# A change to a kernel

A Trainium2 kernel in raw Bass. Each change is traced through the code before it is run; then its result is given, and at the end why.

## The inputs

From the reference program:

~~~python
D_MODEL = 1024
BATCH = 1
SEQ = 128
DEPTH = 2
DEC_BATCH = 1
DEC_SEQ = 128
PAST_LEN = 128
GRID_W = 64
EPS = 1e-6
MIN_GATE = 1e-30
ROPE_BASE = 10000.0
Q_BLOCK = 128
H_DA = 8
DA_QK = 32
DA_V = 64
H_RET = 4
RET_DK = 64
RET_DV = 64
RET_CHUNK = 64
H_HG = 4
HG_DK = 64
HG_DV = 64
HG_CHUNK = 16
D_DA_QK = H_DA * 2 * DA_QK
D_DA_V = H_DA * DA_V
D_RET_QK = H_RET * RET_DK
D_RET_V = H_RET * RET_DV
D_HG_K = H_HG * HG_DK
D_HG_V = H_HG * HG_DV
IN_SPLITS = (D_DA_QK, D_DA_QK, D_DA_V,
             D_RET_QK, D_RET_QK, D_RET_V, D_RET_V,
             D_HG_K, D_HG_K, D_HG_K, D_HG_V, D_HG_V)
D_IN = 2 * D_DA_QK + D_DA_V + 2 * D_RET_QK + 2 * D_RET_V + 3 * D_HG_K + 2 * D_HG_V
D_MIX = D_DA_V + D_RET_V + D_HG_V
N_EXPERTS = 16
N_GROUPS = 4
EXPERTS_PER_GROUP = 4
TOP_K = 2
D_EXPERT = 512
MASKED_SCORE = -2.0
kernel_name = "hybrid_diffusion_prefix_step"
~~~

The reference program's inputs, by name, type and shape:

~~~text
x_prompt: float32 [1, 128, 1024]
x_sample: float32 [1, 128, 1024]
cache_k: float32 [1, 2, 128, 8, 2, 32]
cache_v: float32 [1, 2, 128, 8, 64]
state_ret: float32 [1, 2, 2, 4, 64, 64]
state_hgrn: float32 [1, 2, 2, 4, 64, 64]
c: float32 [1, 1024]
c_ctx: float32 [1024]
w_in: float32 [2, 1024, 3840]
w_out: float32 [2, 1024, 1024]
w_ada: float32 [2, 1024, 6144]
b_ada: float32 [2, 6144]
norm_mix: float32 [2, 1024]
norm_ffn: float32 [2, 1024]
da_qnorm: float32 [2, 32]
da_knorm: float32 [2, 32]
da_lambda: float32 [2, 4, 32]
da_subln: float32 [2, 64]
ret_decay: float32 [2, 2, 4]
ret_norm: float32 [2, 64]
hg_lb: float32 [2, 256]
hg_norm: float32 [2, 64]
w_router: float32 [1024, 16]
router_bias: float32 [16]
w_gate: float32 [2, 16, 1024, 512]
w_up: float32 [2, 16, 1024, 512]
w_down: float32 [2, 16, 512, 1024]
~~~

## The kernel

This version passes the check below. Parts that the changes do not touch are left out, as marked.

~~~python
import itertools
import math
from contextlib import ExitStack
import numpy as np
import concourse.bass as bass
from concourse import mybir
from concourse.alu_op_type import AluOpType as ALU
P = 128
D = 1024
KC = D // P
L = 2
NG = 2
D_IN = 3840
NH, DQ, DV = 8, 32, 64
HR, DR = 4, 64
# ... lines 16 to 23 left out
KH = KC // 2
BLK = 512
# ... lines 26 to 31 left out
T_Q, T_K, T_V, T_RV, T_RG, T_GI, T_GG = 0, 512, 1024, 1536, 1792, 2048, 2304
T_OF = {"a": T_Q, "b": T_K, "v": T_V, "s": T_RV, "i": T_GI}
N_TOK = 2560
LN_LOW = 2.0 ** -60
GRID_W = 64
def host_constants():
# ... lines 38 to 53 left out
    at = [(32 * (2 * a + h), g) for h in range(2) for a in range(2) for g in range(NG)]
    c["pickm"] = np.stack([t == row + g for row, g in at], 1)
    at = [(32 * j, g) for j in range(4) for g in range(NG)]
    c["pickg"] = np.stack([(t == row + g) | (t == row + NG) for row, g in at], 1)
    rows = P // GRID_W
# ... lines 59 to 98 left out
class Counts:
# ... lines 100 to 102 left out
        self.last = None
# ... lines 104 to 112 left out
    def before(self, sem, l=None):
        return self.value(sem, f"L{self.l if l is None else l}", 0)
    def of(self, *label, l=None):
        return self.sem(self.find(label, l)[0])
    def at(self, *label, l=None):
        return self.value(*self.find(label, l))
    def makes(self, *label):
        self.last = (label[0], *self.led.made(label[0], label))
        return self.sem(label[0])
    def last_value(self):
        return self.value(*self.last)
    def claim(self, b):
        where, n = self.led.made(f"bank{b}_claim")
        t = self.led.totals
        for w in SECTIONS:
            t[(f"bank{b}_free", w)] = t.get((f"bank{b}_full", w), 0)
        return self.value(f"bank{b}_free", where, n - 1)
    def fills(self, b, *label):
        self.led.made(f"bank{b}_full", label)
        return self.sem(f"bank{b}_full")
    def freed(self, read, *label):
        sem, where, n = self.find(read)
        sem = sem.replace("_full", "_free")
        if label:
            self.led.found[((where, self.led.turn) if where[0] == "T" else where, *label)] = (sem, where, n)
        self.last = (sem, where, n)
        return self.sem(sem)
    def bank(self, *read):
        return int(self.find(read)[0][4])
# ... lines 142 to 147 left out
def build(nc, io, known, final=False):
# ... lines 149 to 155 left out
    with ExitStack() as ctx:
        sems = {}
        def S(name):
            if name not in sems:
                sems[name] = ctx.enter_context(nc.semaphore(name))
            return sems[name]
        def sb(name, *shape):
            return ctx.enter_context(nc.sbuf_tensor(name, [P, *shape], f32))
        ps = ctx.enter_context(nc.psum_tensor("ps", [P, 8, BLK], f32))
        ring = sb("ring", RING, KH, BLK)
        x = sb("x", NG, D)
        proj = sb("proj", NG, N_TOK)
        xs = sb("xs", NG, D)
        hnT = sb("hnT", KC, NG * P)
# ... lines 170 to 207 left out
        kd = sb("kd", 2, HR, 2 * DR)
        qT, kTs, cT = sb("qT", NG, 4, P), sb("kT", 4, P), sb("cT", 4, 2, P)
        eP = sb("eP", 2, 4 * BLK)
        wT = sb("wT", 2, 2 * BLK)
        rqT, rkT = sb("rqT", 2, NG * P), sb("rkT", 2, NG * P)
# ... lines 213 to 226 left out
        rows = xs[:].rearrange("p g (k q) -> p g k q", k=KC)
        gbuf1 = xy[:].rearrange("p a h t -> p a (h t)")
        gbuf2 = eP[:].rearrange("p a n -> p (a n)")[:, 0:NG * D].rearrange("p (g n) -> p g n", g=NG)
        swish_of = {"gg": sq[:, 0:BLK].rearrange("p (g n) -> p g n", g=NG), "rg": sq[:, BLK:D].rearrange("p (g n) -> p g n", g=NG)}
# ... lines 231 to 238 left out
        def by_k(s, n):
            return flat_slot(s)[:, 0:KH * n].rearrange("p (k n) -> p k n", n=n)
        def tok(g):
            return slice(g * P, (g + 1) * P)
# ... lines 243 to 252 left out
        def eslot(g, p):
            return 0 if g == 0 else 1 - p
# ... lines 255 to 270 left out
        def _(sp):
# ... lines 272 to 276 left out
            def load(dst_cols, src, s=None):
# ... lines 278 to 285 left out
                sp.dma_start(dst_cols(s), src).then_inc(S(f"slot{s}_loaded"), 16)
# ... lines 287 to 334 left out
        def _(pe):
            c = Counts(led, S)
            led.where = "start"
            n_slots, n_tr, owed = [0], [0], []
# ... lines 339 to 341 left out
            def pay(ins):
                if owed:
                    ins.then_inc(S(f"slot{owed.pop(0)}_used"), 1)
# ... lines 345 to 351 left out
            def sweep(out, lhs, rhs, n, free_group=False):
                for k in range(n):
                    last = mm(out, lhs(k), rhs(k), start=(k == 0), stop=(k == n - 1), skip_group_check=free_group)
                    if k < n - 1:
                        pay(last)
                return last
            def step_pattern(i, d):
                return C["tri"][:, (2 * i + d) * P:(2 * i + d + 1) * P]
            def bank_of_transposes(label, sources, b=None):
                if b is None:
                    b = (0, 3)[n_tr[0] % 2]
                    n_tr[0] += 1
                pe.wait_ge(S(f"bank{b}_free"), c.claim(b))
                for i, src in enumerate(sources):
                    last = nc.tensor.transpose(ps[:, b, i * P:(i + 1) * P], src, C["ident"][:])
# ... lines 367 to 378 stand in the diff
            def claim_for_norm():
                b = (0, 3)[n_tr[0] % 2]
                n_tr[0] += 1
                pe.wait_ge(S(f"bank{b}_free"), c.claim(b))
                return b
            def normalized(stage, factors, ahead=(None, None), first=None):
                for g in range(NG):
                    xv = x[:, g].rearrange("p (k q) -> p k q", k=KC)
                    for h in range(2):
# ... lines 388 to 392 left out
                            pe.wait_ge(c.of(factors, g), c.at(factors, g))
                        for k in range(KH):
                            last = mm(ps[:, b, k * P:(k + 1) * P], xv[:, KH * h + k, :], diag[:, g, :], start=True, stop=True)
                            if k < KH - 1:
                                pay(last)
                        last.then_inc(c.fills(b, stage + "T", g, h), 1)
# ... lines 399 to 407 stand in the diff
            ada_done = [0, 0]
            def ada_step(l, what, k):
                b = 1
                if k == 0:
                    pe.wait_ge(S(f"bank{b}_free"), c.claim(b))
                s = slot()
                cols = ring[:, s].rearrange("p k n -> p (k n)")
                for j in range(4):
                    last = mm(ps[32 * j:32 * j + 32, b, :], silT[:, k, :], cols[:, j * BLK:(j + 1) * BLK], start=(k == 0), stop=(k == KC - 1))
                    if not (k == KC - 1 and j == 3):
                        pay(last)
                owed.append(s)
                if k == KC - 1:
                    last.then_inc(c.fills(b, "ada", l, what), 1)
# ... lines 422 to 426 left out
            for l in range(L):
                c.l = l
                led.where = f"L{l}"
                def modulation_by_feature(l, norm, b=0):
                    pe.wait_ge(c.of("modX", l, norm), c.at("modX", l, norm))
                    pe.wait_ge(S(f"bank{b}_free"), c.claim(b))
                    for k in range(KC):
                        at, h = P * (k % KH), k // KH
                        last = mm(ps[:, b, 4 * k:4 * k + 4], modX[:, at:at + P], C["pickm"][:, 4 * h:4 * h + 4], start=True, stop=True)
                        if k < KC - 1:
                            pay(last)
                    last.then_inc(c.fills(b, "modT", l, norm), 1)
# ... lines 439 to 460 left out
                turn_of_banks = itertools.cycle((2, 3, 0))
                def next_bank():
                    b = next(turn_of_banks)
                    pe.wait_ge(S(f"bank{b}_free"), c.claim(b))
                    return b
                def by_head(name, p, ss):
# ... lines 467 to 475 left out
                    last.then_inc(c.fills(b, "projP", name, p), 1)
                    if p:
                        owed.extend(ss)
                def by_head_and_group(name, p, ss):
# ... lines 480 to 482 left out
                    for g in range(NG):
                        for hl in range(2):
                            h = 2 * p + hl
                            for k in range(KC):
                                if not hl and not k % KH:
                                    wait_for_input(g, k // KH)
# ... lines 489 to 493 left out
                    last.then_inc(c.fills(b, "projP", name, p), 1)
                def queries_by_head_pair(ss):
# ... lines 496 to 501 left out
                    last.then_inc(c.fills(b, "projP", "q"), 1)
                    owed.extend(ss)
                def by_head_pair(a, hp, ss, b=None):
# ... lines 505 to 510 left out
                    if hp:
                        last.then_inc(c.fills(b, "projP", "r", a), 1)
# ... lines 513 to 515 left out
                def by_token(name, g, half, ss, b=None):
# ... lines 517 to 521 left out
                    if half:
                        last.then_inc(c.fills(b, "projP", name, g), 1)
# ... lines 524 to 526 left out
                def diagonal(g):
                    pe.wait_ge(c.of("hq"), c.at("hq"))
                    b = 4 + 2 * g
                    pe.wait_ge(S(f"bank{b}_free"), c.claim(b))
                    for h in range(HR):
                        last = mm(ps[:, b, h * P:(h + 1) * P], X[:, h, tok(g)], Y[:, h, tok(g)], start=True, stop=True)
                    last.then_inc(c.fills(b, "hD", g), 1)
                def level(g, lv):
                    b = 4 + 2 * g
                    for r in range(2):
                        pe.wait_ge(S(f"bank{b + r}_free"), c.claim(b + r))
# ... lines 538 to 561 left out
                def hg_keys():
                    pe.wait_ge(c.of("hM", 0), c.at("hM", 0))
                    bank_of_transposes(("hkd",), [F[:, h, tok(0)] for h in range(HR)], next(turn_of_banks))
                def end_state(i, name, vals):
                    b = next_bank()
                    pe.wait_ge(c.of(name + "kdS"), c.at(name + "kdS"))
                    for h in range(HR):
                        last = mm(ps[:, b, h * DR:(h + 1) * DR], kd[:, i, h, :], proj[:, 0, vals + h * DR:vals + (h + 1) * DR], start=True, stop=True)
                    last.then_inc(c.fills(b, name + "state"), 1)
# ... lines 571 to 574 left out
                def da_scores(g, p):
                    nk, nm = 1 + g, 4 // (1 + g)
                    for j in range(4):
                        pe.wait_ge(S(f"bank{4 + j}_free"), c.claim(4 + j))
                    pe.wait_ge(c.of("qT", g), c.at("qT", g))
                    pe.wait_ge(c.of("kT", g), c.at("kT", g))
                    if g:
                        pe.wait_ge(c.of("kTc", g), c.at("kTc", g))
                    for mi in range(nm):
                        m = p * nm + mi
                        for j in range(4):
# ... lines 586 to 588 left out
                            if mi == nm - 1:
                                last.then_inc(c.fills(4 + j, "score", g, p, j), 1)
# ... lines 591 to 596 left out
                def da_values(g, p):
                    s, n = eslot(g, p), 8 // (1 + g)
                    pe.wait_ge(c.of("projS", "v", g), c.at("projS", "v", g))
                    b = next_bank()
                    for i in range(2):
                        if c.of("wT", g, p, i) is not S(f"bank{b}_free"):
                            pe.wait_ge(c.of("wT", g, p, i), c.at("wT", g, p, i))
# ... lines 604 to 608 left out
                    last.then_inc(c.fills(b, "dao", g, p), 1)
                def ret_scores(g):
                    for hl in range(2):
                        pe.wait_ge(S(f"bank{4 + 2 * g + hl}_free"), c.claim(4 + 2 * g + hl))
                    pe.wait_ge(c.of("projS", "r", 0), c.at("projS", "r", 0))
                    pe.wait_ge(c.of("projS", "r", 1), c.at("projS", "r", 1))
                    for hp in range(2):
                        for hl in range(2):
                            q = slice(64 * hl, 64 * hl + 64)
                            last = mm(ps[:, 4 + 2 * g + hl, hp * P:(hp + 1) * P], rkT[q, hp, tok(g)], rqT[q, hp, tok(g)], start=True, stop=True)
                            if hp:
                                last.then_inc(c.fills(4 + 2 * g + hl, "rS", g, hl), 1)
                def ret_values(g):
                    pe.wait_ge(c.of("projS", "s", g), c.at("projS", "s", g))
# ... lines 623 to 632 left out
                    last.then_inc(c.fills(b, "ro", g), 1)
# ... lines 634 to 637 left out
                def ada_behind(name):
                    ada_steps(ADA_BEHIND[l]["fqabirvs".index(name)])
# ... lines 640 to 687 left out
                ada_behind("r")
                hg_values(1)
                bank_of_transposes(("ctxkT", 1), [ctxk[:, m * P:(m + 1) * P] for m in range(4)], next(turn_of_banks))
                ss = open_block("v")
                b = by_token("v", 0, 0, ss)
                da_scores(1, 0)
                by_token("v", 0, 1, ss, b)
                hg_keys()
                da_weights(0, 0)
                b = by_token("v", 1, 0, ss)
# ... lines 698 to 705 stand in the diff
                ret_scores(0)
# ... lines 707 to 714 stand in the diff
                ret_values(0)
                by_token("s", 1, 1, ss, b)
# ... lines 717 to 737 stand in the diff
                    normalized("hn2", "xn2", (None, lambda b: stream_zeros(b, 3)))
                pe.wait_ge(c.of("zeroed"), c.at("zeroed"))
                for b in range(4, 8):
                    pe.wait_ge(S(f"bank{b}_free"), c.claim(b))
                    mm(ps[:, b, :], zeros[:, 0:P], zeros[:, 0:BLK], start=True, stop=False, skip_group_check=True)
                pe.wait_ge(S("bank2_free"), c.claim(2))
                for g in range(NG):
                    if g:
                        next_layers(1)
                    copied_group("hn2", g)
                    last = sweep(ps[0:NE, 2, tok(g)], lambda k: wrt[:, k, :], lambda k: hnT[:, k, tok(g)], KC)
                last.then_inc(c.fills(2, "router"), 1)
                pe.wait_ge(S("bank2_free"), c.claim(2))
                pe.wait_ge(c.of("rexp"), c.at("rexp"))
                for g in range(NG):
                    last = mm(ps[:, 2, g * NE:(g + 1) * NE], rexpT[:, tok(g)], C["ident"][0:NE, 0:NE], start=True, stop=True)
                last.then_inc(c.fills(2, "routerT"), 1)
# ... lines 755 to 762 left out
                pe.wait_ge(S("bank2_free"), c.claim(2))
# ... lines 764 to 771 left out
                last.then_inc(c.fills(2, "ahead"), 1)
# ... lines 773 to 777 left out
                pe.wait_ge(S("bank0_free"), c.claim(0))
                stream_zeros(0, 5)
                mm(ps[:, 0, :], zeros[:, 0:P], zeros[:, 0:BLK], start=True, stop=True).then_inc(c.fills(0, "idle"), 1)
                mm(ps[:, 0, :], zeros[:, 0:P], zeros[:, 0:BLK], start=True, stop=True).then_inc(S("bank0_free"), 1)
                pe.wait_ge(S("rounds"), l + 2)
                c.cum[l + 1] = count_of_rounds(pe, l + 1)
                with pe.Fori(c.cum[l], c.cum[l + 1]) as r:
# ... lines 785 to 787 left out
                    def gather(t):
                        led.turn = t
                        pe.wait_ge(c.of("seat", 0), c.at("seat", 0))
                        for half in range(2):
                            pe.wait_ge(S(f"bank{half}_free"), c.claim(half))
# ... lines 793 to 797 left out
                            last.then_inc(c.fills(half, "xT", half), 1)
# ... lines 799 to 805 left out
                    for t in range(TURNS):
                        led.turn = t
                        for i in range(2):
                            pe.wait_ge(S(f"bank{2 + i}_free"), c.claim(2 + i))
# ... lines 810 to 820 left out
                            last.then_inc(c.fills(2 + i, "gu", i), 1)
# ... lines 822 to 834 left out
                        for h in range(2):
                            pe.wait_ge(S(f"bank{2 + h}_free"), c.claim(2 + h))
                        for half in range(2):
                            pair = [slot(8 + 2 * half + e) for e in range(2)]
                            rows_of = [flat_slot(s).rearrange("p (k n) -> p k n", k=KE // 2) for s in pair]
                            for h in range(2):
# ... lines 841 to 848 left out
                                if half:
                                    last.then_inc(c.fills(2 + h, "yP", h), 1)
# ... lines 851 to 857 left out
                for b in range(4, 8):
                    last = mm(ps[:, b, :], zeros[:, 0:P], zeros[:, 0:BLK], start=False, stop=True, skip_group_check=True)
                    last.then_inc(c.fills(b, "y", b - 4), 1)
            assert not owed
        @block.vector
        def _(dve):
# ... lines 864 to 867 left out
            def st(ins, *label):
                ins.then_inc(c.makes(*(label or (step[0],))), 1)
                dve.wait_ge(S(c.last[0]), c.last_value())
# ... lines 871 to 887 left out
            for l in range(L):
# ... lines 889 to 891 left out
                def normed(stage):
                    for g in range(NG):
                        dve.wait_ge(c.of(stage + "r", g), c.at(stage + "r", g))
                        st(ts(diag[:, g], C["ident"][:], stat[:, g, 2:3], None, ALU.mult), stage, g)
                def modulation_by_feature(l, norm):
                    dve.wait_ge(c.of("modT", l, norm), c.at("modT", l, norm))
                    b = c.bank("modT", l, norm)
                    both = modTs[:, l, 2 * norm:2 * norm + 2]
                    tt(both.rearrange("p a k g -> p k a g"), ps[:, b, 0:2 * KC * NG].rearrange("p (k a g) -> p k a g", a=2, g=NG),
                       badaTs[:, l, 2 * norm:2 * norm + 2].rearrange("p a (k o) -> p k a o", o=1).broadcast_to([P, KC, 2, NG]), ALU.add).then_inc(c.freed(("modT", l, norm)), 1)
                    dve.wait_ge(S(c.last[0]), c.last_value())
                    st(stt(out=modTs[:, l, 2 * norm + 1], in0=modTs[:, l, 2 * norm + 1], scalar=1.0, in1=nrmTs[:, l, norm].rearrange("p (k o) -> p k o", o=1).broadcast_to([P, KC, NG]), op0=ALU.add, op1=ALU.mult), "modS", l, norm)
                normed("xn1")
                def shifted(stage, a):
                    if c.l or a:
                        dve.wait_ge(c.of("modS", l, a, l=l - (a == 0)), c.at("modS", l, a, l=l - (a == 0)))
                    for g, h in ((0, 0), (0, 1), (1, 0)):
                        dve.wait_ge(c.of(stage + "T", g, h), c.at(stage + "T", g, h))
# ... lines 910 to 913 left out
                        ins.then_inc(c.freed((stage + "T", g, h), stage + "S", g, h), 1)
                        dve.wait_ge(S(c.last[0]), c.last_value())
                if l == 0:
                    for h in range(2):
                        dve.wait_ge(c.of("hn1T", 0, h), c.at("hn1T", 0, h))
                        b = c.bank("hn1T", 0, h)
                        v.tensor_copy(hnT[:, KH * h:KH * (h + 1), 0:P], ps[:, b].rearrange("p (k t) -> p k t", k=KH)).then_inc(c.freed(("hn1T", 0, h)), 1)
                        dve.wait_ge(S(c.last[0]), c.last_value())
# ... lines 922 to 927 left out
                    for k in range(KC):
                        ins = ts(hnT[:, k, 0:P], hnT[:, k, 0:P], modT[:, 1, k, 0:1], modT[:, 0, k, 0:1], ALU.mult, ALU.add)
                        if k % KH == KH - 1:
                            ins.then_inc(c.makes("hn1S0", k // KH), 1)
# ... lines 932 to 969 left out
                def gates(p):
                    E, R = e2[:, p], F[:, 2 * p:2 * p + 2, :].rearrange("p h t -> p (h t)")
                    dve.wait_ge(c.of("projP", "f", p), c.at("projP", "f", p))
                    b = c.bank("projP", "f", p)
                    ts(E, ps[:, b], -80.0, None, ALU.max).then_inc(c.freed(("projP", "f", p), "zc", p), 1)
                    dve.wait_ge(S(c.last[0]), c.last_value())
# ... lines 976 to 987 left out
                def queries():
                    E = e2[:, 0]
                    dve.wait_ge(c.of("qe"), c.at("qe"))
                    b = c.bank("projP", "q")
                    st(ts(E, E, 1.0, None, ALU.add))
                    st(v.reciprocal(E, E))
                    for to, at in ((Y, 0), (X, 64)):
                        for hl in range(2):
                            q = slice(64 * hl, 64 * hl + 64)
                            ins = tt(to[at:at + 64].rearrange("p (hp hl) t -> p hl hp t", hl=2)[:, hl], dhd(ps[q, b]), dhd(E[q]), ALU.mult)
                            if to is X and hl:
                                ins.then_inc(c.freed(("projP", "q"), "hq"), 1)
                                dve.wait_ge(S(c.last[0]), c.last_value())
                            else:
                                st(ins)
                def swish(name, col, groups=range(NG)):
                    for g in groups:
                        e = swish_of[name][:, g]
                        dve.wait_ge(c.of(name, g), c.at(name, g))
                        st(ts(e, e, 1.0, None, ALU.add))
# ... lines 1008 to 1017 stand in the diff
                    b = c.bank("hD", g)
                    st(tt(X[64:128, :, tok(g)], X[64:128, :, tok(g)], F[64:128, :, tok(g)], ALU.mult), "hX", g, 0)
                    tt(A[:, g], ps[:, b].rearrange("p (h t) -> p h t", h=HR), C["ident"][:].rearrange("p (o t) -> p o t", o=1).broadcast_to([P, HR, P]), ALU.mult).then_inc(c.freed(("hD", g)), 1)
                    dve.wait_ge(S(c.last[0]), c.last_value())
                def level(g, lv):
                    n, b = NLV - lv, 1 << lv
                    for r in range(2):
                        dve.wait_ge(c.of("hS", g, lv, r), c.at("hS", g, lv, r))
                    keep = half_blocks(X[:, :, tok(g)], lv, 0)
# ... lines 1027 to 1029 left out
                    for r in range(2):
                        bank = 4 + 2 * g + r
# ... lines 1032 to 1034 left out
                        v.copy_predicated(out=half_blocks(A[:, g], lv, 1 - r), mask=mask, data=ps[:, bank, 0:256].rearrange("p (h n b) -> p h n b", h=HR, b=b)).then_inc(c.freed(("hS", g, lv, r), *lab), 1)
                        dve.wait_ge(S(c.last[0]), c.last_value())
# ... lines 1037 to 1043 left out
                def squares_of_maps(g):
                    dve.wait_ge(c.of("projS", "a", g), c.at("projS", "a", g))
                    dve.wait_ge(c.of("projS", "b", g), c.at("projS", "b", g))
# ... lines 1047 to 1066 left out
                def group_norm(read, n, w, g, at, base):
# ... lines 1068 to 1074 left out
                    tt(out, ps[:, b, 0:m].rearrange("p (h d) -> p h d", h=n), sums.rearrange("p (h o) -> p h o", o=1).broadcast_to([P, n, 64]), ALU.mult).then_inc(c.freed(read), 1)
                    dve.wait_ge(S(c.last[0]), c.last_value())
# ... lines 1077 to 1086 left out
                def query_columns(g):
                    dve.wait_ge(c.of("daqT", g), c.at("daqT", g))
                    v.tensor_copy(qT[:, g], ps[:, c.bank("daqT", g)].rearrange("p (m t) -> p m t", m=4)).then_inc(c.freed(("daqT", g), "qT", g), 1)
                    dve.wait_ge(S(c.last[0]), c.last_value())
# ... lines 1091 to 1113 left out
                def ret_decayed(g):
                    for hl in range(2):
# ... lines 1116 to 1118 left out
                        tt(pick(rA[:, g]), ps[:, 4 + 2 * g + hl, 0:256].rearrange("p (h t) -> p h t", h=2), pick(decT[:]), ALU.mult).then_inc(c.freed(("rS", g, hl), *lab), 1)
                        dve.wait_ge(S(c.last[0]), c.last_value())
# ... lines 1121 to 1128 left out
                for lv in range(NLV):
                    if lv == 2:
                        evac_block("b")
                    if lv == 6:
                        evac_block("i")
# ... lines 1134 to 1138 left out
                        normed_maps(0)
                    if lv == 4:
                        squares_of_maps(1)
                    if lv == 5:
                        normed_maps(1)
                merged(0)
# ... lines 1145 to 1152 stand in the diff
                query_columns(1)
                differences(0, 0)
# ... lines 1155 to 1190 stand in the diff
                        dve.wait_ge(c.of("gate1"), c.at("gate1"))
                        dve.wait_ge(c.of("out", n, g), c.at("out", n, g))
                        tt(t1[:, 0:256], ps[:, 4 + 2 * (n % 2) + g, 0:256], gbuf1[:, g, sl], ALU.mult).then_inc(c.freed(("out", n, g)), 1)
                        dve.wait_ge(S(c.last[0]), c.last_value())
                        lab = ("x1", g) if n == 3 else ()
                        st(tt(x[:, g, sl], x[:, g, sl], t1[:, 0:256], ALU.add), *lab)
# ... lines 1197 to 1201 left out
                ts(rt[:, 3].rearrange("p g e -> p (g e)"), ps[:, 2, 0:NG * NE], 1.0, None, ALU.add).then_inc(c.freed(("routerT",)), 1)
                dve.wait_ge(S(c.last[0]), c.last_value())
# ... lines 1204 to 1237 left out
                red(need[:, 0:1], ps[:, 2, 2 * NE:3 * NE], ALU.max).then_inc(c.freed(("ahead",)), 1)
                dve.wait_ge(S(c.last[0]), c.last_value())
# ... lines 1240 to 1244 left out
                def at(a, g, t):
                    return a[:, g, t * 2:t * 2 + 2].rearrange("p (e o) -> p e o", o=1).broadcast_to([P, 2, SLOTS])
# ... lines 1247 to 1252 left out
                with dve.Fori(c.cum[l], c.cum[l + 1]) as r:
# ... lines 1254 to 1256 left out
                    for t in range(TURNS):
# ... lines 1258 to 1274 left out
                        tt(gs, ps[:, 2], ge, ALU.mult).then_inc(c.freed(("gu", 0)), 1)
                        dve.wait_ge(S(c.last[0]), c.last_value())
                        dve.wait_ge(c.of("gu", 1), c.at("gu", 1))
                        tt(act, ps[:, 3], gs, ALU.mult).then_inc(c.freed(("gu", 1), "act"), 1)
                        dve.wait_ge(S(c.last[0]), c.last_value())
                        dve.wait_ge(c.of("seatT"), c.at("seatT"))
                        v.tensor_copy(seatT, ps[:, 1, 0:NG * P].rearrange("p (g s) -> p g s", g=NG)).then_inc(c.freed(("seatT",), "seatTs"), 1)
                        dve.wait_ge(S(c.last[0]), c.last_value())
                        dve.wait_ge(c.of("yP", 1), c.at("yP", 1))
                        v.tensor_copy(ys[:, 1], ps[:, 3]).then_inc(c.freed(("yP", 1), "ys", 1), 1)
                        dve.wait_ge(S(c.last[0]), c.last_value())
                step[0] = "dve_step"
                led.where = f"A{l}"
                for g in range(NG):
                    for h in range(2):
# ... lines 1290 to 1292 left out
                        tt(t1[:, 0:BLK], ps[:, 4 + 2 * g + h], gbuf2[:, g, sl], ALU.mult).then_inc(c.freed(("y", 2 * g + h)), 1)
                        dve.wait_ge(S(c.last[0]), c.last_value())
# ... lines 1295 to 1297 left out
        def _(acte):
            c = Counts(led, S)
            led.where = "start"
            def st(ins, *label):
                ins.then_inc(c.makes(*(label or (step[0],))), 1)
                acte.wait_ge(S(c.last[0]), c.last_value())
            act_ = nc.scalar.activation
            step = ["act_step"]
            def ex_(out, in_, scale=1.0, **k):
                return act_(out, in_, AF.Exp, scale=scale, **k)
# ... lines 1308 to 1311 left out
            def evac(read, out, *label, fn=None):
                acte.wait_ge(c.of(*read), c.at(*read))
                b = c.bank(*read)
                src = ps[:, b]
                (nc.scalar.copy(out, src) if fn is None else fn(src)).then_inc(c.freed(read, *label), 1)
                acte.wait_ge(S(c.last[0]), c.last_value())
# ... lines 1318 to 1325 left out
            for l in range(L):
# ... lines 1327 to 1337 left out
                def store(dst, src):
                    acte.dma_start(dst, src).then_inc(S("stored"), 16)
# ... lines 1340 to 1342 left out
                def modulation(l, what, norm):
                    if l and not norm:
                        acte.wait_ge(c.of("modT", 0, 1), c.at("modT", 0, 1))
                    evac(("ada", l, what), modX[:], "modX", l, norm)
                def shifted(stage, a):
                    acte.wait_ge(c.of("modS", l, a, l=l - (a == 0)), c.at("modS", l, a, l=l - (a == 0)))
                    for h in (1,):
                        acte.wait_ge(c.of(stage + "T", 1, h), c.at(stage + "T", 1, h))
# ... lines 1351 to 1354 left out
                        ins.then_inc(c.freed((stage + "T", 1, h), stage + "S", 1, h), 1)
                        acte.wait_ge(S(c.last[0]), c.last_value())
                if l == 0:
# ... lines 1358 to 1361 left out
                    for k in range(KC):
                        ins = act_(hnT[:, k, P:2 * P], hnT[:, k, P:2 * P], AF.Identity, bias=modT[:, 0, k, 1:2], scale=modT[:, 1, k, 1:2])
                        if k % KH == KH - 1:
                            ins.then_inc(c.makes("hn1S1", k // KH), 1)
# ... lines 1366 to 1373 left out
                def layer_constants():
# ... lines 1375 to 1384 left out
                    for d in range(2):
                        for h in range(HR):
                            lab = ("decT", 0) if (d and h == HR - 1) else ()
                            st(ex_(t1[:, h * P:(h + 1) * P] if d else decT[:, h], C["dist"][:, d * P:(d + 1) * P], rdec[:, d * HR + h:d * HR + h + 1]), *lab)
                    led.found[(led.where, "decT")] = led.found[(led.where, "decT", 0)]
                    for d in range(2):
                        for hp in range(2):
                            st(ex_(decin[:, d, hp], C["inpos"][:, d * P:(d + 1) * P], rdecH[:, d, hp:hp + 1]), "decin", 2 * d + hp)
                    led.found[(led.where, "decin")] = led.found[(led.where, "decin", 3)]
                    for d in range(2):
                        st(ex_(decend[:, :, d], rdec[:, d * HR:(d + 1) * HR], C["endpos"][:, d:d + 1]), "decend", d)
                    led.found[(led.where, "decend")] = led.found[(led.where, "decend", 1)]
                def evac_block(name):
                    evac(("projP", name, 1), proj[:, 1, T_OF[name]:T_OF[name] + BLK], "projS", name, 1)
                def swish(name, block_, col, groups=range(NG)):
# ... lines 1400 to 1412 stand in the diff
                    acte.wait_ge(c.of("nmax", g, p), c.at("nmax", g, p))
                    for j in range(4):
                        for mi in range(nm):
                            i = mi * 4 + j
                            ins = ex_(eP[:, s, i * nk * P:(i + 1) * nk * P], ps[:, 4 + j, mi * nk * P:(mi + 1) * nk * P], DQ ** -0.5, bias=neg[:, i:i + 1], accum_out=sums[:, i:i + 1])
                        lab = ("expd", g, p) if j == 3 else ()
                        ins.then_inc(c.freed(("score", g, p, j), *lab), 1)
                        acte.wait_ge(S(c.last[0]), c.last_value())
                def weights(g, p):
# ... lines 1422 to 1429 stand in the diff
                    evac(("projP", "r", a), None, "projS", "r", a, fn=lambda src: act_(to[:].rearrange("p h t -> p (h t)"), src, AF.Copy, scale=scale))
                for p in range(2):
                    acte.wait_ge(c.of("zc", p), c.at("zc", p))
                    st(ex_(e2[:, p], e2[:, p], -1.0), "ze", p)
                acte.wait_ge(c.of("projP", "q"), c.at("projP", "q"))
                acte.wait_ge(c.of("hk", 0), c.at("hk", 0))
                st(ex_(e2[:, 0], ps[:, c.bank("projP", "q")], -1.0), "qe", 0)
                led.found[(led.where, "qe")] = led.found[(led.where, "qe", 0)]
                layer_constants()
                evac_block("a")
                if l == 0:
                    gate_rows(0)
                evac_block("b")
                for g in range(NG):
                    acte.wait_ge(c.of("qkm", g), c.at("qkm", g))
                    rstd(g, slice(32, 64), DQ, ("qkr", g))
                evac_block("i")
                swish("gg", "i", T_GG)
                evac(("dakT", 0), kTs[:].rearrange("p m t -> p (m t)"), "kT", 0)
# ... lines 1449 to 1467 stand in the diff
                acte.wait_ge(c.of("projS", "v", 0), c.at("projS", "v", 0))
                store(ap["o_k"][0].rearrange("l t h r d -> t l (h r d)")[:, one(l)].rearrange("t l n -> t (l n)"), proj[:, 0, T_K:T_K + BLK])
                store(ap["o_v"][0].rearrange("l t h d -> t l (h d)")[:, one(l)].rearrange("t l n -> t (l n)"), proj[:, 0, T_V:T_V + BLK])
# ... lines 1471 to 1487 stand in the diff
                acte.wait_ge(c.of("stored"), c.at("stored"))
                for h in range(2):
                    for g in range(NG):
                        evac(("rows", g, h), xs[:, g, h * BLK:(h + 1) * BLK], "rowsS", g, h)
                if l + 1 < L:
                    gate_rows(l + 1)
                acte.wait_ge(S("rounds"), l + 2)
                c.cum[l + 1] = count_of_rounds(acte, l + 1)
                with acte.Fori(c.cum[l], c.cum[l + 1]) as r:
                    c.t = r
                    led.where = f"T{l}"
                    step[0] = "act_turn"
                    def gathered(t):
                        led.turn = t
                        for half in range(2):
                            evac(("xT", half), None, "xTs", half, fn=lambda src: nc.scalar.copy(xT[:, KH * half:KH * (half + 1), :], src.rearrange("p (k s) -> p k s", k=KH)))
# ... lines 1504 to 1523 left out
        def _(pool):
# ... lines 1525 to 1527 left out
            for name, lot in (("cond_dma", [(condT[:], ap["cond"])]),
                              ("begin_dma", [(x[:, 0], ap["x_prompt"][0]), (x[:, 1], ap["x_sample"][0]), (C["begin"][:], ap["begin"])]),
                              ("mod_dma", [(mods[:], ap["mods"])])):
                for dst, src in lot:
                    pool.dma_start(dst, src).then_inc(S(name), 16)
                led.made(name, (name,), 16 * len(lot))
            for l in range(L):
                c.l = l
                led.where = f"L{l}"
                if l:
                    for g in range(NG):
                        pool.wait_ge(c.of("mixed", g, l=l - 1), c.at("mixed", g, l=l - 1))
                loads = [(rowp[:], ap["rows"][one(l)].broadcast_to([P, N_ROW])), (ctx_[:], ap["ctx"][l]), (s0h[:], ap["s0h"][l])]
                for i in range(2):
# ... lines 1542 to 1548 stand in the diff
                for dst, src in loads:
                    pool.dma_start(dst, src).then_inc(S("params"), 16)
                led.made("params", ("params",), 16 * len(loads))
                if l:
                    pool.wait_ge(S("rounds"), l + 1)
                    c.cum[l] = count_of_rounds(pool, l)
                def put(ins, *label):
                    ins.then_inc(c.makes(*label), 1)
                    pool.wait_ge(S(c.last[0]), c.last_value())
# ... lines 1558 to 1576 left out
                for a in range(2):
                    for h in range(2):
                        row = 32 * (2 * a + h)
                        pool.dma_start(modG[row:row + NG, l], ap["b_ada"][one(l), (2 + 3 * a) * D + h * BLK:(2 + 3 * a) * D + (h + 1) * BLK].broadcast_to([NG, BLK]), accum_op=ALU.add).then_inc(S("bias"), 16)
                led.made("bias", ("bias",), 64)
                pool.wait_ge(c.of("bias"), c.at("bias"))
                for a in range(2):
                    for h in range(2):
                        row = 32 * (2 * a + h)
                        pool.dma_start(gates_out[l, a, :, h * BLK:(h + 1) * BLK], modG[row:row + NG, l]).then_inc(S("gates_out"), 16)
                led.made("gates_out", ("gates_out",), 64)
                pool.wait_ge(c.of("gates_out"), c.at("gates_out"))
                for a, (buf, name) in enumerate(((gbuf1, "gate1"), (gbuf2, "gate2"))):
# ... lines 1590 to 1592 left out
                    else:
                        for g in range(NG):
                            pool.wait_ge(c.of("mixed", g), c.at("mixed", g))
# ... lines 1596 to 1632 left out
def kernel(**inputs):
    import concourse.bacc as bacc
    from concourse.bass_utils import run_bass_kernel_spmd
    weights = laid_out(inputs)
# ... lines 1637 to 1655 left out
~~~

## The check

Each version is built for the chip and then run in the instruction-level simulator with its race detector on. The run must end, and the outputs must be finite and agree with the reference within bounds. A version can fail by a data race, a semaphore race, a deadlock, NaN or inf, wrong values, a read of memory that it has not written, or a refusal by the build. The simulator fills memory that was never written with NaN and refuses most reads of bytes that still belong to an earlier tile.

## Change 1, to the kernel above

~~~diff
--- before.py
+++ after.py
@@ -367,12 +367,11 @@
                     if i < len(sources) - 1:
                         pay(last)
                 last.then_inc(c.fills(b, *label), 1)
-            def transposed(stage, rows, groups):
-                for g in groups:
-                    pe.wait_ge(c.of(rows, g), c.at(rows, g))
-                    xv = xs[:, g].rearrange("p (k q) -> p k q", k=KC)
-                    for h in range(2):
-                        bank_of_transposes((stage + "T", g, h), [xv[:, 4 * h + k, :] for k in range(4)])
+            def transposed(stage, rows, g, banks=(None, None)):
+                pe.wait_ge(c.of(rows, g), c.at(rows, g))
+                xv = xs[:, g].rearrange("p (k q) -> p k q", k=KC)
+                for h in range(2):
+                    bank_of_transposes((stage + "T", g, h), [xv[:, 4 * h + k, :] for k in range(4)], banks[h])
             def stream_zeros(b, n):
                 for _ in range(n):
                     mm(ps[:, b, :], zeros[:, 0:P], zeros[:, 0:BLK], start=True, stop=True, skip_group_check=True)
@@ -399,9 +398,6 @@
             def copied_group(stage, g):
                 for h in range(2):
                     pe.wait_ge(c.of(stage + "S", g, h), c.at(stage + "S", g, h))
-            def copied(stage):
-                for g in range(NG):
-                    copied_group(stage, g)
             for b in range(8):
                 pe.sem_inc(c.makes(f"bank{b}_free"), 1)
             pe.wait_ge(c.of("silT"), c.at("silT"))
@@ -698,8 +694,8 @@
                 da_scores(1, 1)
                 by_token("v", 1, 1, ss, b)
                 da_weights(1, 0)
+                ada_behind("v")
                 end_state(1, "h", T_GI)
-                ada_behind("v")
                 da_values(0, 0)
                 ss = open_block("s")
                 b = by_token("s", 0, 0, ss)
@@ -707,8 +703,7 @@
                 ret_scores(1)
                 da_values(1, 0)
                 by_token("s", 0, 1, ss, b)
-                if not l:
-                    modulation_by_feature(l, 1, next(turn_of_banks))
+                modulation_by_feature(l, 1, next(turn_of_banks))
                 da_weights(1, 1)
                 bank_of_transposes(("rkd",), [rkT[:, hp, tok(0)] for hp in range(2)], next(turn_of_banks))
                 b = by_token("s", 1, 0, ss)
@@ -717,21 +712,25 @@
                 ada_behind("s")
                 da_values(1, 1)
                 ret_values(1)
+                transposed("mix", "mixed", 0, (6, 7))
                 ada_steps(len(LATER[l]))
                 end_state(0, "r", T_RV)
-                transposed("mix", "mixed", (0,))
-                if l:
-                    modulation_by_feature(l, 1, 2)
-                transposed("mix", "mixed", (1,))
-                copied("mix")
+                def out_of(n, g, ss):
+                    b = 4 + 2 * (n % 2) + g
+                    pe.wait_ge(S(f"bank{b}_free"), c.claim(b))
+                    last = sweep(ps[:, b, 0:256], lambda k: hnT[:, k, tok(g)], lambda k: by_k(ss[k // KH], 256)[:, k % KH, :], KC)
+                    last.then_inc(c.fills(b, "out", n, g), 1)
+                    if g:
+                        owed.extend(ss)
                 for n in range(4):
                     ss = [slot(), slot()]
-                    for g in range(NG):
-                        b = 4 + 2 * (n % 2) + g
-                        pe.wait_ge(S(f"bank{b}_free"), c.claim(b))
-                        last = sweep(ps[:, b, 0:256], lambda k: hnT[:, k, g * P:(g + 1) * P], lambda k: by_k(ss[k // KH], 256)[:, k % KH, :], KC)
-                        last.then_inc(c.fills(b, "out", n, g), 1)
-                    owed.extend(ss)
+                    if not n:
+                        copied_group("mix", 0)
+                    out_of(n, 0, ss)
+                    if not n:
+                        transposed("mix", "mixed", 1)
+                        copied_group("mix", 1)
+                    out_of(n, 1, ss)
                 if l + 1 < L:
                     normalized("hn2", "xn2", (lambda b: next_layers(2), lambda b: next_layers(1)))
                 else:
@@ -1008,10 +1007,20 @@
                         st(v.reciprocal(e, e))
                         here = proj[:, g, col:col + 256]
                         st(tt(here, here, e, ALU.mult), name + "S", g)
-                def evac_block(name):
-                    dve.wait_ge(c.of("projP", name, 0), c.at("projP", name, 0))
-                    b = c.bank("projP", name, 0)
-                    v.tensor_copy(proj[:, 0, T_OF[name]:T_OF[name] + BLK], ps[:, b]).then_inc(c.freed(("projP", name, 0), "projS", name, 0), 1)
+                def evac_block(name, g=0):
+                    dve.wait_ge(c.of("projP", name, g), c.at("projP", name, g))
+                    b = c.bank("projP", name, g)
+                    v.tensor_copy(proj[:, g, T_OF[name]:T_OF[name] + BLK], ps[:, b]).then_inc(c.freed(("projP", name, g), "projS", name, g), 1)
+                    dve.wait_ge(S(c.last[0]), c.last_value())
+                def weights(g, p):
+                    s = eslot(g, p)
+                    for i in range(2):
+                        dve.wait_ge(c.of("wPT", g, p, i), c.at("wPT", g, p, i))
+                        v.tensor_copy(wT[:, s, i * BLK:(i + 1) * BLK], ps[:, c.bank("wPT", g, p, i)]).then_inc(c.freed(("wPT", g, p, i), "wT", g, p, i), 1)
+                        dve.wait_ge(S(c.last[0]), c.last_value())
+                def hg_keys():
+                    dve.wait_ge(c.of("hkd"), c.at("hkd"))
+                    v.tensor_copy(kd[:, 1].rearrange("p h n -> p (h n)"), ps[:, c.bank("hkd")]).then_inc(c.freed(("hkd",), "hkdS"), 1)
                     dve.wait_ge(S(c.last[0]), c.last_value())
                 def diagonal(g):
                     dve.wait_ge(c.of("hD", g), c.at("hD", g))
@@ -1145,8 +1154,8 @@
                 merged(1)
                 st(v.memset(zero, 0.0), "zeroed", 0)
                 led.found[(led.where, "zeroed")] = led.found[(led.where, "zeroed", 0)]
+                query_columns(0)
                 rotated_maps(1)
-                query_columns(0)
                 swish("gg", T_GG)
                 maxima(0, 0)
                 gated_norm("ho", hnorm, 0, 28, 768, T_GG)
@@ -1155,36 +1164,37 @@
                 gated_norm("ho", hnorm, 1, 28, 768, T_GG)
                 maxima(1, 0)
                 evac_block("v")
+                hg_keys()
+                weights(0, 0)
                 differences(1, 0)
                 dve.wait_ge(c.of("projS", "r", 0), c.at("projS", "r", 0))
                 dve.wait_ge(c.of("decin"), c.at("decin"))
                 st(tt(rqi[:], rqT[:, :, tok(1)].rearrange("p (o h) t -> p o h t", o=1).broadcast_to([P, 2, 2, P]), decin[:], ALU.mult), "rqi", 1)
                 maxima(1, 1)
+                evac_block("v", 1)
+                weights(1, 0)
                 differences(1, 1)
                 da_norm(0, 0)
                 ret_decayed(0)
                 ret_decayed(1)
+                evac_block("s")
                 da_norm(1, 0)
-                evac_block("s")
-                if not l:
-                    modulation_by_feature(l, 1)
+                modulation_by_feature(l, 1)
                 dve.wait_ge(c.of("rkd"), c.at("rkd"))
                 dve.wait_ge(c.of("decend"), c.at("decend"))
                 tt(kd[:, 0].rearrange("p h (r d) -> p h r d", r=2), ps[:, c.bank("rkd"), 0:256].rearrange("p (h o d) -> p h o d", h=HR, o=1).broadcast_to([P, HR, 2, DR]), decend[:].rearrange("p h (r o) -> p h r o", o=1).broadcast_to([P, HR, 2, DR]), ALU.mult).then_inc(c.freed(("rkd",), "rkdS"), 1)
                 dve.wait_ge(S(c.last[0]), c.last_value())
                 swish("rg", T_RG, (0,))
                 gated_norm("ro", rnorm, 0, 24, 512, T_RG, "mixed", 0)
+                swish("rg", T_RG, (1,))
+                def mixed_columns(g):
+                    dve.wait_ge(c.of("mixT", g, 0), c.at("mixT", g, 0))
+                    v.tensor_copy(hnT[:, 0:KH, tok(g)], ps[:, c.bank("mixT", g, 0)].rearrange("p (k t) -> p k t", k=KH)).then_inc(c.freed(("mixT", g, 0), "mixS", g, 0), 1)
+                    dve.wait_ge(S(c.last[0]), c.last_value())
                 da_norm(1, 1)
-                swish("rg", T_RG, (1,))
+                mixed_columns(0)
                 gated_norm("ro", rnorm, 1, 24, 512, T_RG, "mixed", 1)
-                if l:
-                    modulation_by_feature(l, 1)
-                for g in range(1):
-                    for h in range(2):
-                        dve.wait_ge(c.of("mixT", g, h), c.at("mixT", g, h))
-                        b = c.bank("mixT", g, h)
-                        v.tensor_copy(hnT[:, 4 * h:4 * h + 4, g * P:(g + 1) * P], ps[:, b].rearrange("p (k t) -> p k t", k=4)).then_inc(c.freed(("mixT", g, h), "mixS", g, h), 1)
-                        dve.wait_ge(S(c.last[0]), c.last_value())
+                mixed_columns(1)
                 for n in range(4):
                     for g in range(NG):
                         sl = slice(n * 256, (n + 1) * 256)
@@ -1400,13 +1410,19 @@
                     for g in groups:
                         acte.wait_ge(c.of("projS", block_, g), c.at("projS", block_, g))
                         st(ex_(swish_of[name][:, g], proj[:, g, col:col + 256], -1.0), name, g)
-                def squares_of(n, at, name, g, *rest):
+                def mixed_columns(g):
+                    evac(("mixT", g, 1), None, "mixS", g, 1, fn=lambda src: nc.scalar.copy(hnT[:, KH:KC, tok(g)], src.rearrange("p (k t) -> p k t", k=KH)))
+                def squares_begun(n, name, g, *rest):
                     read = (name, g, *rest)
                     acte.wait_ge(c.of(*read), c.at(*read))
                     b = c.bank(*read)
                     st(act_(nsq[:, 0:n * 64], ps[:, b, 0:n * 64], AF.Square), "sq_" + name, g, *rest)
+                def squares_ended(n, at, name, g, *rest):
                     acte.wait_ge(c.of("ms_" + name, g, *rest), c.at("ms_" + name, g, *rest))
                     rstd(g, slice(at, at + n), 64, ("rs_" + name, g, *rest))
+                def squares_of(n, at, name, g, *rest):
+                    squares_begun(n, name, g, *rest)
+                    squares_ended(n, at, name, g, *rest)
                 def exponentials(g, p):
                     nk, nm, s = 1 + g, 4 // (1 + g), eslot(g, p)
                     neg, sums = (rt[:, 4 * s + i, :, :].rearrange("p g e -> p (g e)") for i in (1, 2))
@@ -1422,8 +1438,9 @@
                     s = eslot(g, p)
                     for i in range(2):
                         evac(("wPT", g, p, i), wT[:, s, i * BLK:(i + 1) * BLK], "wT", g, p, i)
-                def end_state(i, name, out):
+                def end_state(i, name):
                     evac((name + "state",), None, name + "stateS", fn=lambda src: nc.scalar.copy(stout[:, i].rearrange("p h e -> p (h e)"), src[:, 0:256]))
+                def store_state(i, out):
                     for d in range(2):
                         store(ap[out][0].rearrange("l r h d e -> r d l h e")[d, :, one(l)].rearrange("d l h e -> d (l h) e"), stout[64 * d:64 * d + 64, i])
                 def ret_columns(a, to, scale):
@@ -1449,19 +1466,15 @@
                 ret_columns(0, rqT, 1.0)
                 squares_of(HR, 28, "ho", 0)
                 exponentials(0, 0)
+                ret_columns(1, rkT, DR ** -0.5)
                 evac(("dakT", 1), None, "kT", 1, fn=lambda src: nc.scalar.copy(cT[:, :, 0, :], src.rearrange("p (m t) -> p m t", m=4)))
-                ret_columns(1, rkT, DR ** -0.5)
+                evac(("ctxkT", 1), None, "kTc", 1, fn=lambda src: nc.scalar.copy(cT[:, :, 1, :], src.rearrange("p (m t) -> p m t", m=4)))
                 squares_of(HR, 28, "ho", 1)
-                evac(("ctxkT", 1), None, "kTc", 1, fn=lambda src: nc.scalar.copy(cT[:, :, 1, :], src.rearrange("p (m t) -> p m t", m=4)))
-                if l == 0:
-                    modulation(l, "y", 1)
+                modulation(l, "y", 1)
                 exponentials(1, 0)
-                evac(("hkd",), kd[:, 1].rearrange("p h n -> p (h n)"), "hkdS")
-                weights(0, 0)
-                evac_block("v")
                 exponentials(1, 1)
-                weights(1, 0)
-                end_state(1, "h", "o_hg")
+                end_state(1, "h")
+                store_state(1, "o_hg")
                 squares_of(8, 16, "dao", 0, 0)
                 squares_of(4, 16, "dao", 1, 0)
                 acte.wait_ge(c.of("qkn", 0), c.at("qkn", 0))
@@ -1471,17 +1484,18 @@
                 weights(1, 1)
                 swish("rg", "s", T_RG, (0,))
                 squares_of(HR, 24, "ro", 0)
+                acte.wait_ge(c.of("projP", "s", 1), c.at("projP", "s", 1))
+                st(ex_(swish_of["rg"][:, 1], ps[:, c.bank("projP", "s", 1), 256:512], -1.0), "rg", 1)
                 evac_block("s")
-                swish("rg", "s", T_RG, (1,))
                 squares_of(4, 20, "dao", 1, 1)
-                squares_of(HR, 24, "ro", 1)
-                if l:
-                    modulation(l, "y", 1)
-                else:
+                squares_begun(HR, "ro", 1)
+                mixed_columns(0)
+                squares_ended(HR, 24, "ro", 1)
+                if not l:
                     modulation(l + 1, "x", 0)
-                end_state(0, "r", "o_ret")
-                for h in range(2):
-                    evac(("mixT", 1, h), None, "mixS", 1, h, fn=lambda src: nc.scalar.copy(hnT[:, 4 * h:4 * h + 4, P:2 * P], src.rearrange("p (k t) -> p k t", k=4)))
+                end_state(0, "r")
+                mixed_columns(1)
+                store_state(0, "o_ret")
                 squares("xn2")
                 shifted("hn2", 1)
                 evac(("router",), None, "rexp", fn=lambda src: ex_(rexpT, src[0:NE, 0:NG * P], -1.0))
@@ -1542,7 +1556,7 @@
                     q = slice(64 * i, 64 * i + 64)
                     loads += [(s0r[q, d].rearrange("p (hp hl) e -> p hl hp e", hl=2)[:, i], ap["s0r"][l, q, d]) for d in range(2)]
                 if not l:
-                    pool.wait_ge(c.of("ada", 0, "x"), c.at("ada", 0, "x"))
+                    pool.wait_ge(c.of("projP", "f", 0), c.at("projP", "f", 0))
                     pool.dma_start(C["later"][:], ap["later"]).then_inc(S("later_dma"), 16)
                     led.made("later_dma", ("later_dma",), 16)
                     pool.wait_ge(c.of("s0r_zero"), c.at("s0r_zero"))
~~~

### Trace

**Step 1. The hunks in order.**
- PE `transposed`: one group per call, optional banks. `copied` is removed.
- PE: `ada_behind("v")` now precedes `end_state(1, "h", T_GI)`.
- PE: `modulation_by_feature(l, 1, ...)` runs for both layers at the old layer 0 place.
- PE tail: mix transposes of group 0 go to banks 6 and 7 before `ada_steps`. `out_of` is interleaved with the group 1 transposes.
- DVE: `evac_block(name, g)`, `weights`, `hg_keys` and `mixed_columns` are new. They touch proj, wT, kd[:, 1] and hnT.
- DVE order: `query_columns(0)` comes earlier, `evac_block("s")` precedes `da_norm(1, 0)`, and `swish("rg", T_RG, (1,))` precedes `da_norm(1, 1)`.
- ACT: `squares_of` is split, the state store is split from its evacuation, and `mixed_columns` is new.
- ACT order: `ctxkT` and `modulation(l, "y", 1)` move. The hkd, weights(0,0), v and weights(1,0) evacuations go to DVE.
- ACT: the exponential of rg for group 1 reads PSUM, before `evac_block("s")`.
- Pool: the `later` load waits for projP f 0 instead of ada x.

**Step 2. Transposes into banks 6 and 7.** Could `ps[:, 6]` still be in use when mix group 0 lands? `bank_of_transposes` does `pe.wait_ge(S(f"bank{b}_free"), c.claim(b))` for the bank passed in. The last printed users of 6 and 7 are `ret_scores(1)`, with 4+2*1+hl = 6, 7, and `ret_decayed(1)` on DVE frees both. Each fill has four 128-column fp32 transposes, 512 columns, exactly one bank. The claim line closes it. The later `out_of(0, 1)` claims bank 6 again, behind the evacuation of mixT 0 0; `out_of(2, 1)` claims it in turn.

**Step 3. hnT under the mix copies.** Could DVE overwrite `hnT[:, 0:KH, tok(0)]` while PE still reads it for the s block? `mixed_columns(0)` waits for mixT 0 0. The transpose was issued after the s matmuls, and the TensorE page states that matmuls start and complete in program order. The ACT half waits on mixT 0 1 alike. Before `out_of(n, 0)` at n = 0, `copied_group("mix", 0)` waits for both halves, and group 1 gets its own `copied_group("mix", 1)`. For n = 1, 2, 3 nothing more is needed, since the PE has already passed those waits. Closed.

**Step 4. Moved evacuations.** Who now writes projS v 1? DVE `evac_block("v", 1)`, releasing `"projS", name, g`; `da_values` waits for that label. wT is written by DVE under `"wT", g, p, i` for (0,0) and (1,0), while ACT still does (1,1). kd[:, 1] is written under "hkdS" and `end_state` waits on `name + "kdS"`. All are fp32 PSUM to SBUF copies, legal on DVE. No label lost its producer.

**Step 5. The rg exponential, group 1.** The new ACT lines are `acte.wait_ge(c.of("projP", "s", 1), ...)`, then `st(ex_(swish_of["rg"][:, 1], ps[:, c.bank("projP", "s", 1), 256:512], -1.0), "rg", 1)`, then `evac_block("s")`. Columns: block s starts at T_RV = 1536 and T_RG = 1792, so 256:512 of the bank is the right source. The bank is released only by the later evacuation, so the read of PSUM itself is safe.

The change moves the signal: "rg" for group 1 is now incremented before proj[:, 1, 1536:2048] is written. Before the change, ACT `swish` waited for `projS s 1` first, so that signal also covered proj.

**Step 6. The consumer.** DVE `swish("rg", T_RG, (1,))` is fully printed. It does `dve.wait_ge(c.of(name, g), c.at(name, g))`, which is ("rg", 1); then `ts` and `reciprocal` on e; then `here = proj[:, g, col:col + 256]` and `tt(here, here, e, ALU.mult)`. That reads and writes proj[:, 1, 1792:2048] in place. Is there any wait on `projS s 1`? None stands inside it.

Does an earlier DVE wait cover it? Before this come `swish("rg", T_RG, (0,))`, which waits ("rg", 0), and `gated_norm("ro", rnorm, 0, ...)`, which consumes ro 0 and its rstd. On ACT both producers, `swish("rg", "s", T_RG, (0,))` and `squares_of(HR, 24, "ro", 0)`, precede the new exponential, hence precede the evacuation. On PE, ro 0 comes from `ret_values(0)`, issued before `by_token("s", 1, 1, ss, b)`, so it cannot depend on the evacuation either. The body of `gated_norm` is left out, but its group 0 call has no printed reason to wait for the group 1 block. `da_norm(1, 1)`, which follows PE's later work, now stands after this swish.

Does a later ACT wait hold the evacuation until DVE is done? `evac` waits only for projP s 1. So nothing orders ACT's write of proj[:, 1, 1536:2048] against DVE's read and write of 1792:2048.

**Step 7. Is the overlap real?** ACT issues the evacuation of 512 fp32 columns directly after the exponential completes; DVE, if waiting there, runs two 256-column operations before the multiply. These are comparable lengths, and DVE may also arrive late and happen to be correct. Either way no semaphore edge exists, and a detector that goes by ordering needs no unlucky timing. If the multiply lands first, the evacuation overwrites the gate with its unswished value. It occurs in layer 0 already, and again in layer 1.

**Step 8. Layer 1 modulation.** ACT `modulation(l, "y", 1)` now stands before `exponentials(1, 0)` in both layers, and PE `da_weights(1, 0)` precedes `ada_behind("v")`. If ada y of layer 1 finished only at or after that, the engines would wait in a circle. The schedule ADA_BEHIND and LATER is left out, so this stays open. In simulated time it would come after layer 0's race.

**Step 9. Other places.** `squares_begun` of ro 1, then ACT `mixed_columns(0)`: this needs mixed 0, which DVE makes before anything that needs ms_ro 1. No circle is printed. nsq is not touched by `mixed_columns`. DVE `mixed_columns(0)` before `gated_norm` of group 1 needs only bank 6 filled. The Pool wait on projP f 0 depends on PE's first blocks; whether anything before them reads `C["later"]` is not printed.

**Step 10. Weighing.** The missing edge in step 6 is present on every schedule and lies in layer 0. The layer 1 circle is only possible. The forecast is a data race on proj[:, 1, 1792:2048] between ACT's `evac_block("s")` and DVE's `swish("rg", T_RG, (1,))`.

Verdict before the run: it fails with a data race (chance of passing: 6 in 100).

### Result

The version failed with a data race.

~~~text
RaceCondition: Single-core race (core 0)
READ(proj) without proper synchronization with prior op WRITE(proj) which is Activation instruction #112, but this READ is only synchronized with Activation instructions through #111.
Prior Instruction I-7407 : ACT TensorCopy wait:S[bank2_full]>=12 out=[dt.float32@proj_set+4096:[[5120, 128], [1, 512]]] in=[dt.float32@ps_set+1024:[[4096, 128], [1, 512]]]  update:S[bank2_free]++1
Current Instruction I-5498 : DVE TensorTensor wait:S[dve_step]>=109 out=[dt.float32@proj_set+4352:[[5120, 128], [1, 256]]] in=[dt.float32@proj_set+4352:[[5120, 128], [1, 256]], dt.float32@sq_set+768:[[1024, 128], [1, 256]]] op=AluOpType.mult  update:S[rgS]++1
~~~

## Why change 1 failed

Another version passed the same check. Against the failing version:

~~~diff
--- before.py
+++ after.py
@@ -1006,6 +1006,8 @@
                         st(ts(e, e, 1.0, None, ALU.add))
                         st(v.reciprocal(e, e))
                         here = proj[:, g, col:col + 256]
+                        block_ = "s" if name == "rg" else "i"
+                        dve.wait_ge(c.of("projS", block_, g), c.at("projS", block_, g))
                         st(tt(here, here, e, ALU.mult), name + "S", g)
                 def evac_block(name, g=0):
                     dve.wait_ge(c.of("projP", name, g), c.at("projP", name, g))
~~~

On ACT the changed order is the exponential of rg for group 1, taken straight from PSUM (`st(ex_(swish_of["rg"][:, 1], ps[...256:512], -1.0), "rg", 1)`), then `evac_block("s")`. The ("rg", 1) signal therefore fires before proj is written. DVE `swish("rg", T_RG, (1,))` waits only for that signal before `tt(here, here, e, ALU.mult)`.

The offsets match. I-7407 writes proj from 2560+1536 = 4096, 512 columns. I-5498 reads 256 columns from 2560+1792 = 4352, with sq at 512+256 = 768. Its ACT ordering reaches #111, while the write is #112.

In the passing kernel ACT ran `evac_block("s")` first, and its `swish` waited for `projS s 1` before the exponential, so the signal covered the write.

The repair's `block_` line and `dve.wait_ge(c.of("projS", block_, g), ...)` put that wait before the multiply; this adds the missing order and cures the race.

The deciding rule comes from the code, where no wait covers the write, and from the message. The Trainium skill's architecture overview says engines run independently and unsynchronised access to the same memory is a real hazard. A chip can thus be harmed: a multiply that lands early reads old bytes and is overwritten with the unswished gate. Not run on a chip.

The trace in hindsight. Steps 5 and 6 decided it: the signal no longer covers the write, and the message names exactly that pair. Step 2 is false where it says "`out_of(0, 1)` claims bank 6 again" and "`out_of(2, 1)` claims it in turn": with b = 4 + 2 * (n % 2) + g both take bank 5, and bank 6 belongs to `out_of(1, 0)` and `out_of(3, 0)`. Its claim line still closes the doubt. Step 6 rested partly on the left-out body of `gated_norm`; the message confirms that it adds no order. Step 8 rested on the left-out ADA_BEHIND and LATER; the repaired version keeps that order and passes, so that circle does not occur. The pass also settles in the simulator the Pool doubt of step 9.

To carry over. When an exponential is moved to read PSUM ahead of the copy into SBUF, check whether a consumer on another engine used its signal as proof that the copy had landed, and look for a wait on the copy's own label before that consumer touches the copied columns.
